# A change to a kernel

A Trainium2 kernel in raw Bass. Each change is traced through the code before it is run; then its result is given, and at the end why.

## The inputs

From the reference program:

~~~python
D_MODEL = 1024
BATCH = 1
SEQ = 512
DEPTH = 2
CHUNK = 64
N_MIXERS = 2
N_RWKV = (DEPTH + 1) // 2
N_MLSTM = DEPTH // 2
EPS = 1e-6
NEG = -1e30
RW_HEAD = 64
RW_HEADS = D_MODEL // RW_HEAD
LORA_W = 64
LORA_A = 64
LORA_G = 160
RW_SEGS = (D_MODEL, LORA_W, D_MODEL, D_MODEL, LORA_A, LORA_G)
RW_IN = sum(RW_SEGS)
GN_EPS = 64e-5
ML_HEADS = 8
ML_QK = D_MODEL // 2 // ML_HEADS
ML_V = D_MODEL // ML_HEADS
ML_QKW = 2 * ML_HEADS * ML_QK
ML_VW = ML_HEADS * ML_V
ML_IN = ML_QKW + 2 * ML_VW + 2 * ML_HEADS
CONV_W = 4
GATE_CAP = 15.0
D_FF = -(-(8 * D_MODEL) // (3 * 256)) * 256
N_RET_LAYERS = (DEPTH + 1) // 2
N_MLA_LAYERS = DEPTH // 2
ROPE_BASE = 10000.0
NORM_EPS = 1e-6
RET_HEADS = 4
RET_QK_DIM = D_MODEL // RET_HEADS
RET_V_DIM = 2 * RET_QK_DIM
RET_WIDTH = RET_HEADS * RET_V_DIM
RET_CHUNK = 128
MLA_HEADS = 16
MLA_NOPE = 128
MLA_ROPE = 64
MLA_V = 128
Q_LORA = 3 * D_MODEL // 4
KV_LORA = D_MODEL // 4
MLA_WIDTH = MLA_HEADS * MLA_V
Q_BLOCK = 128
PLE_DIM = 256
def setup_inputs(seed=0):
    out = dict(first_inputs(seed))
    for name, value in second_inputs(seed + 1).items():
        if name != "x":
            out[name + "_2"] = value
    return out
def setup_inputs(seed=0):
    import zlib
    import numpy as np
    out = dict(_drawn_inputs(seed))
    spreads = {}
    factors = {'rw_w2': 8.0,
     'rw_a0': 7.294,
     'rw_k_k': 6.302,
     'rw_k_a': 4.843,
     'rw_gn_w': 5.672,
     'rw_gn_b': 7.45,
     'ml_conv_b': 8.0,
     'ml_b_i': 23.401,
     'ml_hn_w': 4.421,
     'post_norm_g_2': 2.753,
     'ret_gn_g_2': 3.352,
     'mla_q_norm_g_2': 5.86,
     'mla_kv_norm_g_2': 3.603}
    for name, (base, spread) in spreads.items():
        noise = np.random.default_rng([zlib.crc32(name.encode()), seed]).standard_normal(out[name].shape)
        drawn = base * np.exp(spread * noise) if base else spread * noise
        out[name] = __import__('jax').numpy.asarray(drawn.astype(out[name].dtype))
    for name, factor in factors.items():
        out[name] = (out[name] * factor).astype(out[name].dtype)
    return out
~~~

## The kernel

This version passes the check below. Parts that the changes do not touch are left out, as marked.

~~~python
from contextlib import ExitStack
import numpy as np
import concourse.bass as bass
from concourse import mybir
F32 = mybir.dt.float32
F32R = mybir.dt.float32r
I32 = mybir.dt.int32
ALU = mybir.AluOpType
ACT = mybir.ActivationFunctionType
AX_X = mybir.AxisListType.X
P = 128
T = 512
D = 1024
KD = D // P
FF = 2816
KF = FF // P
EPS = 1e-6
GN_EPS = 64e-5
SLOT = 2048
SLOTS = 4
SBUF = 229344
LORA, LORA_G = 64, 160
HEAD = 64
ML_HEADS, ML_QK, ML_V, CONV_W, GATE_CAP = 8, 64, 128, 4, 15.0
RET_HEADS, RET_QK, RET_V = 4, 256, 512
MLA_HEADS, NOPE, ROPE, Q_LORA, KV_LORA, PLE = 16, 128, 64, 768, 256, 256
# ... lines 27 to 31 left out
    return out, at_
VEC, VEC_COLS = columns([
    ("ada_b", 96), ("mix", 6 * KD), ("w0", KD), ("a0", KD), ("k_k", KD), ("k_a", KD), ("r_k", KD),
# ... lines 35 to 41 stand in the diff
        self.sem, self.n = sem, 0
    def take(self, k):
        base = self.n
        self.n += k
        return base
# ... lines 47 to 60 left out
class Chip:
    def __init__(self, nc, ctx, io):
        self.nc, self.ctx, self.io = nc, ctx, io
        self.tallies = {}
        self.top = (nc.sbuf_base + 31) // 32 * 32
# ... lines 66 to 70 left out
        self.x_offset = self.top
# ... lines 72 to 74 left out
        self.ring = self.keep("ring", [P, SLOTS, SLOT])
        self.ring_low = self.over("ring_low", [P, SLOTS, SLOT], F32R, ring_offset)
        self.ones = self.keep("ones", [P, P])
        self.ident = self.keep("ident", [P, P])
# ... lines 79 to 85 left out
        self.gn_eps = self.keep("gn_eps", [P, 1])
        self.bank = [ctx.enter_context(nc.psum_tensor(f"bank{n}", [P, 512], F32)) for n in range(8)]
        self.w_full = [self.sem(f"w_full{s}") for s in range(SLOTS)]
# ... lines 89 to 93 left out
        self.w_high = self.over("w_high", [P, 2, SLOT], F32R, self.limit)
# ... lines 95 to 98 left out
    def k(self, name):
        a, b = CONST[name]
        return self.const[:, a:b]
# ... lines 102 to 108 left out
        self.top = self.floor
# ... lines 110 to 117 left out
    def keep(self, name, shape, dt=F32):
        size = 1
        for n in shape[1:]:
            size *= n
        self.names += 1
        t = self.nc.alloc_sbuf_tensor_at(f"{name}_{self.names}", shape, dt, offset=self.top)
        self.top += (size * 4 + 31) // 32 * 32
        assert self.top <= self.limit, (name, self.top)
        return t
    def over(self, name, shape, dt, offset):
        self.names += 1
        return self.nc.alloc_sbuf_tensor_at(f"{name}_{self.names}", shape, dt, offset=offset)
    def keep_pair(self, name, shape):
        offset = self.top
# ... lines 132 to 144 left out
    def keep_warm(self, pe, n):
        for _ in range(n):
            pe.matmul(self.bank[7][:, 0:P], self.ident[:, :], self.ones[:, :], start=True, stop=True)
    def slot(self, b, kt):
        return self.ring[:, b % SLOTS, 0:(SLOT // kt) * kt].rearrange("p (k n) -> p k n", k=kt)
    def wait_block(self, pe, b, i=0):
        pe.wait_ge(self.w_full[b % SLOTS], 16 * (b // SLOTS + 1) + 16 * i)
# ... lines 152 to 157 left out
    def pe_features(self, pe, b0, u0, n, kt, rhs, before=None, split=None):
        cols = 2 * P
        def split_body(i, s):
            split.wait(pe, b0 + s, i)
            self.wait_pair(pe, u0 + s, i)
            parts = split.parts(b0 + s, kt, cols)
# ... lines 164 to 184 left out
    def pe_first(self, pe, b, u, kt, rhs, before, split):
        split.wait(pe, b)
        self.wait_pair(pe, u)
        parts = split.parts(b, kt, 2 * P)
# ... lines 189 to 195 left out
    def pe_tokens(self, pe, b0, u0, n, kt, lhs, before=None, split=None):
        cols = 2 * P
# ... lines 198 to 228 left out
    def pe_long(self, pe, b0, u0, tiles, halves, kt, rhs, before=None, split=None):
        per = 2 * halves
# ... lines 231 to 260 left out
    (w_high, w_low), (x_high, x_low) = parts, moving
# ... lines 262 to 264 left out
class Split:
    def __init__(self, chip, b0, n, offset=None):
        self.c, self.b0, self.prefetched, self.swapped = chip, b0, False, False
        self.high_buf = chip.w_high if offset is None else chip.over("w_high", [P, 2, SLOT], F32R, offset)
        self.rounded, self.rest = (Step(chip, name, n, chip.tally(f"{name}{chip.phase % 2}"))
                                   for name in ("w_rounded", "w_rest"))
    def high(self, act, b, i=0, cols=SLOT, behind=None):
        self.c.wait_block(act, b, i)
        if behind is not None:
            act.wait_ge(self.c.gemm_done, 2 * (behind + 1))
        elif b - self.b0 >= 2 or self.prefetched or not isinstance(i, int):
            act.wait_ge(self.c.gemm_done, 2 * (b - 1) + 8 * i)
        act.activation(self.high_buf[:, b % 2, 0:cols], self.c.ring[:, b % SLOTS, 0:cols], ACT.Copy)\
           .then_inc(self.rounded.sem, 1)
    def place(self, b):
        n = b - self.b0
        return 1 - n if self.swapped and n < 2 else n
    def low(self, pool, b, i=0, cols=SLOT):
        pool.wait_ge(self.rounded.sem, self.rounded.of(self.place(b)) + 4 * i)
        pool.tensor_tensor(self.c.ring_low[:, b % SLOTS, 0:cols], self.c.ring[:, b % SLOTS, 0:cols],
                           self.high_buf[:, b % 2, 0:cols].bitcast(F32), ALU.subtract).then_inc(self.rest.sem, 1)
    def wait(self, pe, b, i=0):
        pe.wait_ge(self.rest.sem, self.rest.of(self.place(b)) + 4 * i)
    def parts(self, b, kt, cols):
        return [a[:, 0:kt * cols].rearrange("p (k n) -> p k n", k=kt)
                for a in (self.high_buf[:, b % 2, :], self.c.ring_low[:, b % SLOTS, :])]
class Norm:
    def __init__(self, chip, src, dst, tiles, gain, shift=None, bank=4, rstd=None, squares=None,
                 high=None, low=None, rooted=False):
        self.rooted = rooted
        self.high, self.low = high, low
        self.sq = squares or dst
        self.c, self.src, self.dst, self.tiles = chip, src, dst, tiles
        self.gain, self.shift, self.bank = gain, shift, chip.bank[bank]
# ... lines 299 to 345 left out
        sem = self.scaled[0] if self.shift or self.high else self.normed[0]
        def rest(k):
            dve.wait_ge(self.rounded[0], self.rounded[1] + k + 1)
            high = self.high(k).bitcast(F32)
            if self.shift:
                dve.scalar_tensor_tensor(out=self.low(k), in0=self.dst(k), scalar=self.shift(k), in1=high,
                                         op0=ALU.add, op1=ALU.subtract).then_inc(self.normed[0], 1)
            else:
                dve.tensor_tensor(self.low(k), self.dst(k), high, ALU.subtract).then_inc(self.normed[0], 1)
# ... lines 355 to 364 left out
    def wait(self, eng, k):
        eng.wait_ge(self.normed[0], self.normed[1] + k + 1)
class Step:
    def __init__(self, chip, name, results, tally=None):
        tally = tally or chip.step_tally()
        self.name, self.sem, self.base = name, tally.sem, tally.take(results)
    def of(self, k):
        return self.base + k + 1
# ... lines 373 to 375 left out
        self.sem = tally.sem
# ... lines 377 to 379 left out
        self.split, self.b0, self.norm = split, b0, norm
        split.prefetched = True
        chip.entries[chip.phase] = self
# ... lines 383 to 385 left out
        self.sq = chip.over("tail_squares", [P, 2, T], F32, offset)
        self.acc = chip.over("tail_sum", [P, T], F32, offset + 8 * T)
        self.cols = chip.over("tail_cols", [P, T // P], F32, offset + 12 * T)
        self.rstd = chip.bank[5]
        self.squared, self.added = Step(chip, "tail_squared", KD), Step(chip, "tail_added", KD - 2)
        self.mean, self.root, self.inverse, self.spread = (Step(chip, "tail_" + n, 1)
                                                           for n in ("mean", "root", "inverse", "spread"))
        chip.tail = self
# ... lines 394 to 447 left out
class RawEntry:
    def __init__(self, chip, split, b0, gain, high, low):
        self.split, self.b0, self.gain, self.high, self.low = split, b0, gain, high, low
        self.rounded, self.rest = (Step(chip, name, KD, chip.tally(f"{name}{chip.phase % 2}"))
                                   for name in ("entry_rounded", "entry_rest"))
        split.prefetched = True
        chip.entries[chip.phase] = self
    def parts(self, k):
        return self.high(k), self.low(k)
    def wait(self, pe, k):
        pe.wait_ge(self.rest.sem, self.rest.of(k))
class RawTail:
# ... lines 460 to 463 left out
        self.sq = chip.over("tail_squares", [P, n, 2, T], F32, offset + 4 * n * T)
        self.squared, self.added = Step(chip, "tail_squared", n * KD), Step(chip, "tail_added", n * (KD - 2))
        self.mean = Step(chip, "tail_mean", n)
        chip.tail = self
    def next(self):
        return self.c.entries[self.phase + 1]
    def tile_scalar(self, act, n):
        nxt, S = self.next(), len(self.scales)
        self.ready(act, n)
        act.activation(nxt.high(n), self.c.x[:, n, :], ACT.Copy, scale=nxt.gain(n)).then_inc(nxt.rounded.sem, 1)
        for i, scale in enumerate(self.scales):
            if n >= 3:
                act.wait_ge(self.added.sem, self.added.of(S * (n - 3) + i))
            act.activation(self.sq[:, i, n % 2, :] if n else self.acc[:, i, :], self.c.x[:, n, :], ACT.Square,
                           scale=scale(n)).then_inc(self.squared.sem, 1)
    def tile_vector(self, dve, n):
        nxt, S = self.next(), len(self.scales)
        dve.wait_ge(nxt.rounded.sem, nxt.rounded.of(n))
        dve.scalar_tensor_tensor(out=nxt.low(n), in0=self.c.x[:, n, :], scalar=nxt.gain(n),
                                 in1=nxt.high(n).bitcast(F32), op0=ALU.mult, op1=ALU.subtract)\
           .then_inc(nxt.rest.sem, 1)
# ... lines 485 to 492 left out
        S = len(self.scales)
# ... lines 494 to 523 left out
CHUNK = 64
NC_ = T // CHUNK
SEGS = ("r", "k", "v", "w", "a", "g")
MIX_ROW = {"r": 0, "w": 1, "k": 2, "v": 3, "a": 4, "g": 5}
class Rwkv:
    def __init__(self, chip):
        size = 4 * KD * T
        self.r_offset, self.k_offset, self.v_offset = chip.top, chip.top + size, chip.top + 2 * size
# ... lines 532 to 534 left out
        self.r, self.k, self.v, self.cum, self.nkk, self.kb = (self.all[:, n, :, :] for n in range(6))
        self.bsum = chip.keep("rw_bsum", [P, T])
        self.sgl = chip.keep("rw_sgl", [P, 2, T])
# ... lines 538 to 546 stand in the diff
    for h in range(2):
        mm = pe.matmul(out[h * HEAD:(h + 1) * HEAD, :], chip.ident[g, col + h:col + h + 1].to_broadcast([32, HEAD]),
                       rows[g, :], start=True, stop=True)
    return mm
def rwkv_project(chip):
    chip.limit = SBUF
# ... lines 553 to 578 left out
    b_wa, b_g, b_l, b_v = (chip.take_blocks(n) for n in (1, 1, 1, 4))
    u_r, u_k, u_wa, u_g, u_l, u_v = (chip.take_groups(n) for n in (4, 4, 1, 1, KD, 4))
    split = Split(chip, b_r, 6, offset=f.cum_offset)
# ... lines 582 to 586 left out
    squared, mean, root, inverse = (Step(chip, "rw_norm", n) for n in (KD, 1, 1, 1))
    unit, shift_mm, shift = Step(chip, "rw_unit", KD), Step(chip, "rw_shift_mm", 4), Step(chip, "rw_shift", 4)
    summed, scale, normed = Step(chip, "rw_summed", 8), Step(chip, "rw_scale", 4), Step(chip, "rw_normed", KD)
    part, mixed = Step(chip, "rw_part", 6 * KD), Step(chip, "rw_mixed", 6 * KD)
    x_rounded, x_rest = Step(chip, "rw_mix_rounded", 3 * KD), Step(chip, "rw_mix_rest", 3 * KD)
    first_done, low = Step(chip, "rw_first_done", 4), Step(chip, "rw_low", 2)
# ... lines 593 to 596 left out
    cum, bsum, bcopy = Step(chip, "rw_cumsum", KD), Step(chip, "rw_bsum", 2), Step(chip, "rw_bsum_copied", 1)
# ... lines 598 to 604 left out
    def tensor(pe):
# ... lines 606 to 630 left out
        parts = [[a[:, n, :].rearrange("p (k n) -> p k n", k=KD) for a in (w_first_high, w_first_low)]
# ... lines 632 to 706 left out
    def scalar(act):
# ... lines 708 to 801 left out
        for n in range(KD):
# ... lines 803 to 808 left out
            act.activation(sigma(n), chip.pair(u)[0][:, :], ACT.Sigmoid,
                           bias=chip.v("w0")[:, n:n + 1]).then_inc(chip.pair_free[u % 2], 1)
            act.activation(f.kb[:, n, :], chip.pair(u)[1][:, :], ACT.Sigmoid,
                           bias=chip.v("a0")[:, n:n + 1]).then_inc(chip.pair_free[u % 2], 1)
# ... lines 813 to 820 left out
    def vector(dve):
# ... lines 822 to 846 left out
        def rest(s, k):
            dve.wait_ge(x_rounded.sem, x_rounded.of(rounds[s] * KD + k))
            dve.tensor_tensor(xs_low[s][:, k, :], raw[s][:, k, :], xs_high[s][:, k, :].bitcast(F32), ALU.subtract)\
               .then_inc(x_rest.sem, 1)
# ... lines 851 to 894 left out
        for n in range(KD):
            evicted(dve, u_l + n, 0)
            dve.tensor_tensor_scan(f.cum[:, n, :], chip.k("chunk_keep"), sigma(n), 0.0, ALU.mult, ALU.add)\
               .then_inc(cum.sem, 1)
# ... lines 899 to 914 left out
    def gpsimd(pool):
        for n in range(2):
            pool.wait_ge(first_rounded.sem, first_rounded.of(n))
            pool.tensor_tensor(w_first_low[:, n, :], w_first[:, n, :], w_first_high[:, n, :].bitcast(F32),
                               ALU.subtract).then_inc(first_rest.sem, 1)
# ... lines 920 to 939 left out
class PerPair:
    def __init__(self, chip, name, per, pairs=KD):
        self.per = per
        self.step = Step(chip, "ch_" + name, per * pairs)
        self.sem = self.step.sem
    def wait(self, eng, p, k=None):
        eng.wait_ge(self.sem, self.step.of(p * self.per + (self.per - 1 if k is None else k)))
def rwkv_chunks(chip):
    f = chip.rwkv
    nc = chip.nc
    NS = 2 * (NC_ // 2)
    half_pairs = KD // 2
    low_top = chip.top
    chip.top = chip.x_offset
    SC = [chip.keep("scores_0", [P, 2, NC_, 3 * CHUNK])]
    bk = chip.keep("keys", [P, NC_, 2 * CHUNK])
    assert chip.top <= chip.x_offset + KD * T * 4
    chip.top = low_top
    SC.append(chip.keep("scores_1", [P, 2, NC_, 3 * CHUNK]))
# ... lines 959 to 975 stand in the diff
        return PerPair(chip, name, n, pairs)
    cleared = Step(chip, "ch_cleared", 3)
    grown, kept, keyed = per("grown", 2), per("kept", 1), per("keyed", 4)
    s_mm, masked = per("s_mm", 4), per("masked", 4)
    bk_mm, bk_out = per("bk_mm", 2), per("bk_out", 2)
    av_mm, a_out, v_out = per("av_mm", 2), per("a_out", 1), per("v_out", 3)
    r_mm, r_out = per("r_mm", 2), per("r_out", 2)
    level = per("level", 4)
# ... lines 984 to 988 left out
    x1_mm, x1_out, y1_mm, y1_out = per("x1_mm", 2), per("x1_out", 2), per("y1_mm", 2), per("y1_out", 2)
    y2_mm, y2_out = per("y2_mm", 2), per("y2_out", 2)
    wu_mm, u_out, w_out = per("wu_mm", 4), per("u_out", 4), per("w_out", 4)
    no_mm, n_out, o_out = per("no_mm", 2), per("n_out", 1), per("o_out", 1)
    gr_mm, g_out, r_add = per("gr_mm", 2), per("g_out", 2), per("r_add", 2)
# ... lines 994 to 1001 stand in the diff
    g1_in, g1_sum = per("g1_in", 16, 2), per("g1_sum", 1, 4)
    ada_in, ada_sum = per("ada_in", 16), per("ada_sum", 2)
    ada_biased, ada_one_plus = Step(chip, "ada_biased", 1), Step(chip, "ada_one_plus", 1)
    def rows(h):
        return slice(64 * h, 64 * h + 64)
    def bank(n, w):
        return chip.bank[n][:, :].rearrange("p (q w) -> p q w", w=w)
    def systems(buf, p):
        return buf[:, p, :].rearrange("p (s n) -> p s n", n=CHUNK)
    def chunk(c):
        return slice(c * CHUNK, (c + 1) * CHUNK)
# ... lines 1013 to 1016 left out
    def tensor(pe):
# ... lines 1018 to 1039 left out
                    mm.then_inc(bk_mm.sem, 1)
        def rows_and_values(p):
            for n in range(4):
# ... lines 1043 to 1052 stand in the diff
            first, second = 4 + 2 * part, 5 + 2 * part
            for n in range(4):
                for par in range(2):
# ... lines 1056 to 1061 left out
        def first_product(q):
            X = XY[q % 2]
            inv_in.wait(pe, q)
            level.wait(pe, q, 1)
# ... lines 1066 to 1071 left out
        def results(q):
# ... lines 1073 to 1076 left out
            if q == KD - 1:
                gated.wait(pe, 1)
# ... lines 1079 to 1082 left out
            if q >= KD - 2:
                gated.wait(pe, 2 * (q - KD + 2))
# ... lines 1085 to 1109 left out
        for p in range(-1, KD + 2):
# ... lines 1111 to 1156 left out
            if B:
                x1_out.wait(pe, q)
                level.wait(pe, q, 3)
# ... lines 1160 to 1188 left out
        for c in range(1, NC_):
            S = (X1, Y1)[(c - 1) % 2]
            for g in range(2):
                u = 2 * c + g
                state.wait(pe, u - 2)
                if c < NC_ - 1:
                    for n in range(half_pairs):
                        for h in range(2):
                            p = half_pairs * g + n
# ... lines 1198 to 1204 stand in the diff
                        p = half_pairs * g + n
                        mm = pe.matmul(bank(2 + g, CHUNK)[rows(h), n, :], S[rows(h), p, :],
                                       f.r[rows(h), p, chunk(c)], start=True, stop=True)
                mm.then_inc(os_mm.sem, 1)
            if c <= 4:
# ... lines 1210 to 1215 stand in the diff
        def grow(p):
            cum = systems(f.cum, p)
# ... lines 1218 to 1220 left out
            act.activation(e[:, :, 1:CHUNK + 1], cum, ACT.Exp, scale=-KAPPA).then_inc(grown.sem, 1)
            act.activation(en[:, :, :], cum, ACT.Exp, scale=KAPPA).then_inc(grown.sem, 1)
            grown.wait(act, p, 0)
            act.activation(ends[:, p, :], e[:, :, CHUNK], ACT.Copy).then_inc(kept.sem, 1)
# ... lines 1225 to 1233 left out
        for p in range(-1, KD + 2):
# ... lines 1235 to 1245 left out
            if C:
# ... lines 1247 to 1260 left out
                act.activation(systems(f.nkk, o), bank(1, CHUNK), ACT.Copy).then_inc(o_out.sem, 1)
# ... lines 1262 to 1269 left out
            if A:
# ... lines 1271 to 1286 left out
                act.activation(V[0:64, 1:NC_:2, :, :], v_[0:64, :, :, :], ACT.Copy).then_inc(v_out.sem, 1)
                act.activation(V[64:P, 2:NC_:2, :, :], v_[64:P, 0:3, :, :], ACT.Copy).then_inc(v_out.sem, 1)
# ... lines 1289 to 1294 left out
            if A:
                for par in range(2):
                    r_mm.wait(act, n, par)
                    act.activation(systems(f.k, n)[rows(par), :, :], bank(1 - par, CHUNK)[rows(par), :, :], ACT.Copy)\
# ... lines 1299 to 1313 stand in the diff
        dve.memset(e[:, :, 0:1], 1.0).then_inc(cleared.sem, 1)
        dve.wait_ge(cleared.sem, cleared.of(2))
# ... lines 1316 to 1391 left out
        def gated_tile(n, first):
            gate_out.wait(dve, n)
            biased.wait(dve, n)
            dve.tensor_tensor(f.v[:, n, :], chip.bank[first + 1][:, :], f.v[:, n, :], ALU.mult).then_inc(gated.sem, 1)
# ... lines 1396 to 1440 left out
                g1_row(3)
        def decay_of(g, c):
# ... lines 1443 to 1448 stand in the diff
        wu_mm.wait(dve, KD - 1)
        for g in range(2):
            dve.tensor_tensor(part(X1, g), f.k[:, half_pairs * g:half_pairs * (g + 1), chunk(0)], decay_of(g, 0),
                              ALU.mult).then_inc(state.sem, 1)
        for c in range(1, NC_ - 1):
            new = (X1, Y1)[c % 2]
            for g in range(2):
                u = 2 * c + g
                base.wait(dve, u - 2)
# ... lines 1458 to 1461 left out
                if c > 1:
                    os_mm.wait(dve, u - 4)
                dve.tensor_tensor(part(new, g), part(Tm, g), decay_of(g, c), ALU.mult).then_inc(state.sem, 1)
# ... lines 1465 to 1474 stand in the diff
            if p >= 2:
                t1_mm.wait(pool, p - 2)
            for n, dst in enumerate((Lm[p % 2], systems(f.kb, p))):
                for par in range(2):
                    pool.tensor_tensor(dst[rows(par), :, :], scores_of(p, par)[:, :, 2 * CHUNK:3 * CHUNK],
                                       chip.k("levels")[rows(par), n * CHUNK:(n + 1) * CHUNK].unsqueeze(1)
                                       .to_broadcast([64, NS, CHUNK]), ALU.mult).then_inc(level.sem, 1)
                    level.wait(pool, p, 2 * n + par)
        o_out.wait(pool, KD - 1)
        r_add.wait(pool, KD - 1)
        for g in range(2):
# ... lines 1486 to 1503 stand in the diff
        r = f.r[:, half_pairs * g:half_pairs * (g + 1), chunk(c)]
        pool.tensor_tensor(r, r, f.nkk[:, half_pairs * g:half_pairs * (g + 1), chunk(c)], ALU.add)\
            .then_inc(summed.sem, 1)
# ... lines 1507 to 1560 left out
        g1_sum.wait(sp, 3)
    diagonal = Step(chip, "ch_diagonal", 1)
    return tensor, scalar, vector, gpsimd, sync
# ... lines 1564 to 1607 stand in the diff
                mm = three(pe, chip.pair(u_o + m // 2)[m % 2][:, :], parts[m // 2], k, slice(m % 2 * P, (m % 2 + 1) * P),
# ... lines 1609 to 1637 stand in the diff
        for n in range(4, KD - 1):
# ... lines 1639 to 1679 stand in the diff
        dve.wait_ge(g1_sum.sem, g1_sum.of(KD // 2 - 1))
        ada_finish(chip, dve, 2 * KD, 3 * KD, ada_biased, ada_one_plus)
        dve.wait_ge(ada_biased.sem, ada_biased.of(0))
        dve.wait_ge(x_back.sem, x_back.landed)
        residual(chip, dve, b_o, u_o, lambda n: chip.mod[:, 16 + n:17 + n], tail)
    chip.floor = chip.base_floor
# ... lines 1686 to 1696 left out
def ffn(chip, layer):
# ... lines 1698 to 1714 left out
    split = Split(chip, b0, KF + 2 * KD)
# ... lines 1716 to 1732 left out
    gated, product = Step(chip, "ffn_gated", KF), Step(chip, "ffn_product", KF)
    rounded, rest = Step(chip, "ffn_rounded", KF), Step(chip, "ffn_rest", KF)
    def tensor(pe):
        chip.pe_first(pe, b0, u0, KD, lambda k: (h_high[:, k, :], h_low[:, k, :]), lambda k: norm.wait(pe, k), split)
        chip.pe_features(pe, b0 + 1, u0 + 1, KF - 1, KD, lambda k: (h_high[:, k, :], h_low[:, k, :]), split=split)
        chip.pe_long(pe, b1, u1, KD, 2, KF // 2, lambda k: (hid_high[:, k, :], hid_low[:, k, :]), split=split,
                     before=lambda k: pe.wait_ge(rest.sem, rest.of(k)))
        tail.tensor(pe)
    def scalar(act):
        def gate(i, s):
            chip.wait_tile(act, b0 + s, 0, i)
            act.activation(silu[:, (u0 + s) % 2, :], chip.pair(u0 + s)[0][:, :], ACT.Silu)\
               .then_inc(gated.sem, 1)
            act.wait_ge(product.sem, product.of(s) + 4 * i)
            act.activation(at(hid_high, 4 * i + s), one(prod[:, s % 2, :]), ACT.Copy).then_inc(rounded.sem, 1)
            split.high(act, b0 + s + 2, i)
# ... lines 1749 to 1817 left out
def mlstm(chip):
# ... lines 1819 to 1821 left out
    W = ML_V + 1
# ... lines 1823 to 1828 left out
    z_low = chip.over("z_low", [P, KD, T], F32R, og_offset)
    m_offset = chip.top
    m_all = chip.keep("m_all", [P, H, T])
    z_high = chip.over("z_high", [P, KD, T], F32R, m_offset)
# ... lines 1833 to 1839 left out
    cols = chip.keep("token_cols", [P, 7, ST, 1])
    rows = chip.keep("gate_rows", [40, 5, T])
# ... lines 1842 to 1850 left out
    b_g, u_g = chip.take_blocks(1), chip.take_groups(1)
    b_v, u_v = chip.take_blocks(4), chip.take_groups(4)
    b_o, u_o = chip.take_blocks(4), chip.take_groups(4)
    b_w, u_w = chip.take_blocks(4), chip.take_groups(4)
    split = Split(chip, b_qk, 17)
# ... lines 1856 to 1858 left out
    gate, gate_v = Step(chip, "ml_gate", 5), Step(chip, "ml_gate_v", 5)
# ... lines 1860 to 1864 left out
    sq, den, power, factor = Step(chip, "ml_sq", ST * H), Step(chip, "ml_den", 5 * H), Step(chip, "ml_pow", 2 * H), \
# ... lines 1866 to 1868 left out
    z_mul, z_rounded, z_ready = Step(chip, "ml_z_product", H), Step(chip, "ml_z_rounded", H), Step(chip, "ml_z", H)
# ... lines 1870 to 1882 left out
        def parts(k):
            return h_high[:, k, :], h_low[:, k, :]
# ... lines 1885 to 2036 left out
        act.activation(lf, lf, ACT.Exp, scale=-GATE_CAP).then_inc(gate.sem, 1)
        act.wait_ge(gate.sem, gate.of(3))
        act.activation(lf, lf, ACT.Ln, bias=chip.ones[32:32 + H, 0:1]).then_inc(gate.sem, 1)
# ... lines 2040 to 2151 left out
        ms, dn, rd, q, root, fac = (cols[:, n, :, :] for n in range(6))
# ... lines 2153 to 2254 left out
    def __init__(self, chip, column, tables_first=False):
        self.chip, self.column = chip, column
# ... lines 2257 to 2294 left out
    def wait(self, eng):
        eng.wait_ge(self.ready.sem, self.ready.of(0))
class Post:
    def __init__(self, chip, y, split, b0, u0):
        self.y, self.split, self.b0, self.u0 = y, split, b0, u0
        chip.post, self.chip, self.phase = self, chip, chip.phase
    def next(self):
        return self.chip.entries[self.phase + 1]
def retention(chip):
    ST, RH = T // P, RET_HEADS
    VT = RET_V // P
# ... lines 2306 to 2309 left out
    z_high = chip.over("z_high", [P, 2 * KD, T], F32R, h_offset)
    z_offset = chip.top
    z = chip.keep("z", [P, 2 * KD, T])
    z_low = chip.over("z_low", [P, 2 * KD, T], F32R, z_offset)
# ... lines 2314 to 2325 left out
    sq = chip.over("o_squared", [P, VT, T], F32, turn_offset)
# ... lines 2327 to 2329 left out
    before = chip.tail
    b_g, u_g = chip.take_blocks(8), chip.take_groups(8)
    heads = [(chip.take_blocks(4), chip.take_groups(4)) for _ in range(RH)]
    b_o, u_o = chip.take_blocks(8), chip.take_groups(4)
    split = Split(chip, b_g, b_o + 8 - b_g)
    entry = RawEntry(chip, split, b_g, lambda n: chip.fold[:, n:n + 1], lambda n: h_high[:, n, :],
                     lambda n: h_low[:, n, :])
    both, roots, inverse = Step(chip, "ret_both", 1), Step(chip, "ret_in_root", 2), Step(chip, "ret_inverse", 2)
    gated, normed, trig = Step(chip, "ret_gated", 16), Step(chip, "ret_normed", KD), Step(chip, "ret_trig", 2)
# ... lines 2339 to 2347 left out
    o_mm, sq_done, ms_mm = Step(chip, "ret_o", RH * VT), Step(chip, "ret_sq", RH * VT), Step(chip, "ret_ms", RH)
# ... lines 2349 to 2753 left out
        def low(k):
            dve.wait_ge(self.rounded.sem, self.rounded.of(k))
            dve.tensor_tensor(self.x_low[:, k, :], x[:, k, :], self.x_high[:, k, :].bitcast(F32), ALU.subtract)\
               .then_inc(self.rest.sem, 1)
# ... lines 2758 to 2767 left out
    def wait(self, pe, k):
        pe.wait_ge(self.rest.sem, self.rest.of(k))
# ... lines 2770 to 2787 left out
        def parts(k):
            return x_high[:, k, :], x_low[:, k, :]
# ... lines 2790 to 2823 left out
def mla(chip):
    ST, H = T // P, MLA_HEADS
    SCALE = float(NOPE + ROPE) ** -0.5
    QT, CT = Q_LORA // P, KV_LORA // P
# ... lines 2828 to 3011 left out
        def gate(n):
            if n % 2:
                split.high(act, b_g + n // 2 + 2, cols=SLOT if n < H - 4 else QT * 2 * P)
            act.wait_ge(gated.sem, gated.of(n))
            act.activation(z[:, n, :], z[:, n, :], ACT.Silu).then_inc(silu.sem, 1)
# ... lines 3017 to 3113 left out
        def gate(n):
            u = u_g + n // 2
            chip.wait_tile(dve, b_g + n // 2, n % 2)
            dve.tensor_tensor(z[:, n, :], chip.pair(u)[n % 2][:, :], rho[:, :], ALU.mult).then_inc(gated.sem, 1)
            dve.wait_ge(gated.sem, gated.of(n))
            dve.sem_inc(chip.pair_free[u % 2], 1)
# ... lines 3120 to 3141 left out
            def rest(n):
                g = u + 1 + n // 2
                dve.wait_ge(raised.sem, raised.of(12 * qt + n))
                if n < 4:
                    dve.scalar_tensor_tensor(out=qn_low[:, n, :], in0=chip.pair(g)[n % 2][:, :], scalar=SCALE,
                                             in1=qn_high[:, n, :].bitcast(F32), op0=ALU.mult, op1=ALU.subtract)\
                       .then_inc(raised_rest.sem, 1)
                else:
                    dve.tensor_tensor(kn_low[:, n - 4, :], chip.pair(g)[n % 2][:, :],
                                      kn_high[:, n - 4, :].bitcast(F32), ALU.subtract).then_inc(raised_rest.sem, 1)
                dve.wait_ge(raised_rest.sem, raised_rest.of(8 * qt + n))
                dve.sem_inc(chip.pair_free[g % 2], 1)
# ... lines 3154 to 3227 left out
def block_trunk(nc, io, phases):
    with ExitStack() as ctx:
# ... lines 3230 to 3286 left out
        def _(pool):
            pool.memset(chip.ident[:, :], 0.0).then_inc(const_ready, 1)
            pool.wait_ge(const_ready, CONSTS - 1)
            pool.affine_select(out=chip.ident[:, :], in_=chip.ident[:, :], compare_op=ALU.not_equal, fill=1.0,
                               base=0, pattern=[[-1, P]], channel_multiplier=1).then_inc(const_ready, 1)
# ... lines 3292 to 3347 left out
def stream_mla(i):
# ... lines 3349 to 3356 left out
    for n in range(0, MLA_HEADS, 4):
        halves = [uq[:, n:n + 4, NOPE + 32 * a:NOPE + 32 * a + 32].reshape(Q_LORA, P) for a in range(2)]
# ... lines 3359 to 3368 left out
def vectors(i):
    conv = tiles(i["ml_conv_w"][0])
    gate = np.zeros((P, 2), np.float32)
    gate[:ML_HEADS, 0], gate[32:32 + ML_HEADS, 1] = i["ml_b_i"][0], i["ml_b_f"][0]
    parts = {
# ... lines 3374 to 3383 left out
def constants():
    out = np.zeros((P, CONST_COLS), np.float32)
    p, q = np.arange(P)[:, None], np.arange(P)[None, :]
# ... lines 3387 to 3393 stand in the diff
        "levels": np.concatenate([(s // (2 * m) == u // (2 * m)) & (s // m % 2 == 0) & (u // m % 2 == 1)
                                  for m in (16, 32)], 1),
        "later": np.where(q > p, np.float32(-1e30), np.float32(0)), "inv_freq": INV_FREQ}
# ... lines 3397 to 3399 left out
_E = np.float32(10000.0)
INV_FREQ = np.stack([_E ** (-np.arange(128, dtype=np.float32) / np.float32(128)),
                     np.tile(_E ** (-np.arange(32, dtype=np.float32) / np.float32(32)), 4)], 1).astype(np.float32)
# ... lines 3403 to 3444 left out
~~~

## The check

Each version is built for the chip and then run in the instruction-level simulator with its race detector on. The run must end, and the outputs must be finite and agree with the reference within bounds. A version can fail by a data race, a semaphore race, a deadlock, NaN or inf, wrong values, a read of memory that it has not written, or a refusal by the build. The simulator fills memory that was never written with NaN and refuses most reads of bytes that still belong to an earlier tile.

## Change 1, to the kernel above

~~~diff
--- before.py
+++ after.py
@@ -35,7 +35,7 @@
     ("gn_w", KD), ("gn_b", KD), ("conv_w", CONV_W * KD), ("conv_b", KD), ("hn_w", KD), ("gate_b", 2),
     ("final_w", KD), ("c", KD), ("pre_g", 2 * KD), ("post_g", 2 * KD), ("ret_gn", 16), ("q_g", 6), ("kv_g", 2)])
 CONST, CONST_COLS = columns([
-    ("block_ones", P), ("head_groups", 64), ("chunk_keep", T), ("causal", P), ("levels", P), ("later", P),
+    ("centring", P), ("head_groups", 64), ("chunk_keep", T), ("causal", P), ("levels", P), ("later", P),
     ("inv_freq", 2)])
 class Tally:
     def __init__(self, sem):
@@ -538,9 +538,9 @@
         chip.floor = chip.top
 def head_group(n):
     return slice(32 * (n % 4), 32 * (n % 4) + 32)
-def sum_heads(chip, pe, out, n, products):
+def sum_heads(chip, pe, out, n, products, cols=slice(0, T)):
     a = n // 4
-    return pe.matmul(out[head_group(n), :], chip.k("head_groups")[:, 32 * a:32 * a + 32], products,
+    return pe.matmul(out[head_group(n), cols], chip.k("head_groups")[:, 32 * a:32 * a + 32], products,
                      start=(a == 0), stop=(a == 1))
 def spread_heads(chip, pe, out, n, rows):
     g, col = head_group(n), 32 * (n % 4) + 2 * (n // 4)
@@ -959,17 +959,20 @@
     UV = [chip.keep(f"u_v_{n}", [P, NC_, 2, CHUNK]) for n in range(2)]
     ada_slot = chip.over("ada_slot", [P, SLOT], F32, chip.ring_offset)
     spare = chip.ring_offset + 4 * SLOT
+    W = chip.keep("w_rows", [P, NS, CHUNK])
+    X1, Y1, Tm = (chip.keep(n, [P, NS, CHUNK]) for n in ("inv", "inv_t", "step_t"))
+    ends = chip.keep("chunk_decay", [P, KD, NC_])
+    assert chip.top <= SBUF - 8 * SLOT
     SC.append(chip.over("scores_2", [P, 2, NC_, 3 * CHUNK], F32, spare))
     UV.append(chip.over("u_v_2", [P, NC_, 2, CHUNK], F32, spare + 24 * NC_ * CHUNK))
-    W = chip.keep("w_rows", [P, NS, CHUNK])
     e, en = chip.keep("decay", [P, NC_, CHUNK + 1]), chip.keep("growth", [P, NC_, CHUNK])
     XY = [chip.keep("inverse_16", [P, 2, NS, CHUNK]),
           chip.over("inverse_16", [P, 2, NS, CHUNK], F32, spare + 32 * NC_ * CHUNK)]
-    X1, Y1, Tm, Lm0 = (chip.keep(n, [P, NS, CHUNK]) for n in ("inv", "inv_t", "step_t", "level"))
+    Lm0 = chip.keep("level", [P, NS, CHUNK])
     Lm = [Lm0, chip.over("level", [P, NS, CHUNK], F32, spare + 40 * NC_ * CHUNK)]
     low_t, sub = chip.keep("block_rows", [64, 272]), chip.keep("block_inverse", [64, 2, 272])
     prod_, half = chip.keep("block_product", [64, 512]), chip.keep("block_half", [64, 8, 8])
-    ends = chip.keep("chunk_decay", [P, KD, NC_])
+    f.sq = chip.over("sq", [P, KD, T], F32, chip.x_offset)
     lt_dram = nc.dram_tensor("scratch_rows", (2, 8, CHUNK + 1, CHUNK), F32, kind="Internal").ap()
     xy_dram = nc.dram_tensor("scratch_inverse", (2, 2, 8, CHUNK + 1, CHUNK), F32, kind="Internal").ap()
     def per(name, n, pairs=KD):
@@ -994,8 +997,11 @@
     US = 2 * (NC_ - 1)
     gs_mm, os_mm = per("state_mm", 1, US - 2), per("state_out_mm", 1, US)
     base, grew, state = per("state_base", 1, US - 2), per("state_grew", 1, US - 2), per("state", 1, US)
-    os_out, summed = per("state_out", 1, US), per("state_summed", 1, US + 2)
+    os_out, summed, late = per("state_out", 1, US - 4), per("state_summed", 1, US - 2), per("state_late", 1, 4)
+    f.sq_done = per("state_square", 1, NC_ - 1)
     b_g = chip.take_blocks(1)
+    b_o = b_g + 1
+    f.o_rounded, f.o_rest = Step(chip, "rw_o_rounded", 2), Step(chip, "rw_o_rest", 8)
     gate_mm, spread_mm, bonus = per("gate_mm", 1), per("bonus_spread", 1), per("bonus", 1)
     gate_out, biased, gated = per("gate_out", 1), per("bonus_biased", 1), per("bonus_gated", 1)
     g1_slot = chip.over("g1_weights", [P, 2, D], F32, chip.ring_offset)
@@ -1043,10 +1049,10 @@
                 mm = pe.transpose(chip.bank[4][:, n * P:(n + 1) * P], f.nkk[:, p, n * P:(n + 1) * P], chip.ident[:, :])
             mm.then_inc(av_mm.sem, 1)
             for n in range(3):
-                pe.transpose(chip.bank[5][:, n * P:(n + 1) * P], f.v[:, p, CHUNK + n * P:CHUNK + (n + 1) * P],
-                             chip.ident[:, :])
-            pe.matmul(chip.bank[5][0:64, 3 * P:], f.v[:, p, chunk(7)], chip.ident[:, :], start=True, stop=True)
-            pe.matmul(chip.bank[5][64:P, 3 * P:], f.v[:, p, chunk(0)], chip.ident[:, :], start=True, stop=True)\
+                pe.matmul(chip.bank[5][:, n * P:(n + 1) * P], f.v[:, p, CHUNK + n * P:CHUNK + (n + 1) * P],
+                          chip.k("centring"), start=True, stop=True)
+            pe.matmul(chip.bank[5][0:64, 3 * P:], f.v[:, p, chunk(7)], chip.k("centring"), start=True, stop=True)
+            pe.matmul(chip.bank[5][64:P, 3 * P:], f.v[:, p, chunk(0)], chip.k("centring"), start=True, stop=True)\
               .then_inc(av_mm.sem, 1)
         def outer(p, part):
             h = part
@@ -1198,7 +1204,9 @@
                             mm = pe.matmul(bank(g, CHUNK)[rows(h), n, :], f.kb[rows(h), p, chunk(c)],
                                            S[rows(h), p, :], start=True, stop=True)
                     mm.then_inc(gs_mm.sem, 1)
-                if c > 1:
+                if c == NC_ - 1:
+                    late.wait(pe, g)
+                elif c > 1:
                     os_out.wait(pe, u - 4)
                 for n in range(half_pairs):
                     for h in range(2):
@@ -1210,6 +1218,11 @@
                 if c > 1:
                     gated.wait(pe, c + 1)
                 gate_tile(3 + c, 4 + 2 * (c % 2))
+            if c in (5, 6):
+                gated.wait(pe, 6)
+                f.sq_done.wait(pe, 3)
+                for n in range(3 * (c - 5), 3 * (c - 4)):
+                    sum_heads(chip, pe, chip.bank[6], n, f.sq[:, n, 0:T // 2], slice(0, T // 2))
         pe.sem_inc(chip.gemm_done, 2)
     def scalar(act):
         act.wait_ge(cleared.sem, cleared.of(2))
@@ -1299,15 +1312,28 @@
                        .then_inc(r_out.sem, 1)
             if p == KD:
                 gate_tile(2, 0)
+        def o_high(s):
+            chip.wait_block(act, b_o + s)
+            act.activation(chip.w_high[:, (b_o + s) % 2, :], chip.ring[:, (b_o + s) % SLOTS, :], ACT.Copy)\
+               .then_inc(f.o_rounded.sem, 1)
+        o_high(0)
         gate_tile(3, 4)
         for c in range(1, NC_):
             for g in range(2):
                 u = 2 * c + g
-                os_mm.wait(act, u - 2)
-                act.activation(f.r[:, half_pairs * g:half_pairs * (g + 1), chunk(c)],
-                               bank(2 + g, CHUNK)[:, 0:half_pairs, :], ACT.Copy).then_inc(os_out.sem, 1)
+                if c < NC_ - 2:
+                    os_mm.wait(act, u - 2)
+                    act.activation(f.r[:, half_pairs * g:half_pairs * (g + 1), chunk(c)],
+                                   bank(2 + g, CHUNK)[:, 0:half_pairs, :], ACT.Copy).then_inc(os_out.sem, 1)
+            if c < NC_ - 1:
+                summed.wait(act, 2 * c - 1)
+            else:
+                late.wait(act, 1)
+            act.activation(f.sq[:, :, chunk(c - 1)], f.r[:, :, chunk(c - 1)], ACT.Square).then_inc(f.sq_done.sem, 1)
             if c <= 4:
                 gate_tile(3 + c, 4 + 2 * (c % 2))
+            if c == 1:
+                o_high(1)
     def vector(dve):
         dve.memset(XY[0][:, :, :, :], 0.0).then_inc(cleared.sem, 1)
         dve.memset(sub[:, :, :], 0.0).then_inc(cleared.sem, 1)
@@ -1443,6 +1469,19 @@
             return ends[:, half_pairs * g:half_pairs * (g + 1), c:c + 1].to_broadcast([P, half_pairs, CHUNK])
         def part(buf, g):
             return buf[:, half_pairs * g:half_pairs * (g + 1), :]
+        def o_low(n):
+            s, part_ = (b_o + n // 4) % SLOTS, slice(n % 4 * 512, (n % 4 + 1) * 512)
+            dve.wait_ge(f.o_rounded.sem, f.o_rounded.of(n // 4))
+            dve.tensor_tensor(chip.ring_low[:, s, part_], chip.ring[:, s, part_],
+                              chip.w_high[:, (b_o + n // 4) % 2, part_].bitcast(F32), ALU.subtract)\
+               .then_inc(f.o_rest.sem, 1)
+        def collect_late(c):
+            for g in range(2):
+                os_mm.wait(dve, 2 * c + g - 2)
+                dve.tensor_tensor(f.r[:, half_pairs * g:half_pairs * (g + 1), chunk(c)],
+                                  bank(2 + g, CHUNK)[:, 0:half_pairs, :],
+                                  f.nkk[:, half_pairs * g:half_pairs * (g + 1), chunk(c)], ALU.add)\
+                   .then_inc(late.sem, 1)
         bonus_tile(3, 4)
         kept.wait(dve, KD - 1)
         n_out.wait(dve, KD - 1)
@@ -1465,10 +1504,14 @@
             if c == 1:
                 gated_tile(3, 4)
             if c <= 4:
+                o_low(2 * c - 2)
                 bonus_tile(3 + c, 4 + 2 * (c % 2))
+                o_low(2 * c - 1)
                 gated_tile(3 + c, 4 + 2 * (c % 2))
+        collect_late(NC_ - 2)
         ada_sum.wait(dve, KD - 1)
         ada_finish(chip, dve, 3 * KD, 5 * KD, ada_biased, ada_one_plus)
+        collect_late(NC_ - 1)
     def gpsimd(pool):
         for p in range(KD):
             masked.wait(pool, p)
@@ -1486,18 +1529,15 @@
             pool.tensor_copy(f.r[:, half_pairs * g:half_pairs * (g + 1), chunk(0)],
                              f.nkk[:, half_pairs * g:half_pairs * (g + 1), chunk(0)]).then_inc(summed.sem, 1)
         y2_mm.wait(pool, KD - 1)
-        for c in range(1, NC_):
+        for c in range(1, NC_ - 1):
             for g in range(2):
                 u = 2 * c + g
                 here = slice(half_pairs * g, half_pairs * (g + 1))
-                if c < NC_ - 1:
-                    state.wait(pool, u - 2)
-                    pool.tensor_tensor(Tm[:, here, :], (X1, Y1)[(c - 1) % 2][:, here, :], f.k[:, here, chunk(c)],
-                                       ALU.add).then_inc(base.sem, 1)
+                state.wait(pool, u - 2)
+                pool.tensor_tensor(Tm[:, here, :], (X1, Y1)[(c - 1) % 2][:, here, :], f.k[:, here, chunk(c)],
+                                   ALU.add).then_inc(base.sem, 1)
                 if c > 1:
                     collect(pool, u - 2)
-        for g in range(2):
-            collect(pool, 2 * (NC_ - 1) + g)
     def collect(pool, u):
         c, g = u // 2, u % 2
         os_out.wait(pool, u - 2)
@@ -1564,44 +1604,47 @@
 def rwkv_output(chip):
     chip.limit = SBUF - 8 * SLOT
     f = chip.rwkv
-    sq = chip.keep("sq", [P, 4, T])
     rows = chip.keep("gn_rows", [P, T])
     b_o, u_o = chip.take_blocks(4), chip.take_groups(4)
     z, scaled = f.k, f.v
     z_high = chip.over("z_high", [P, KD, T], F32R, f.nkk_offset)
     z_low = chip.over("z_low", [P, KD, T], F32R, f.v_offset)
-    split, split_last = Split(chip, b_o, 2), Split(chip, b_o + 2, 2, offset=f.r_offset)
+    split_last = Split(chip, b_o + 2, 2, offset=f.r_offset)
     tail = Tail(chip, f.kb_offset, u_o)
     x_back, g1_in = Load(chip), Load(chip)
     g1 = chip.keep("g1_weights", [P, KD // 2, D])
     g1_sum = Step(chip, "rw_g1_sum", KD // 2)
     ada_biased, ada_one_plus = Step(chip, "ada_biased", 1), Step(chip, "ada_one_plus", 0)
-    mean_mm, centred, sq_done = Step(chip, "rw_mean", KD), Step(chip, "rw_centred", KD), Step(chip, "rw_sq", KD)
-    var_mm, root, inverse = Step(chip, "rw_var", KD), Step(chip, "rw_root", 1), Step(chip, "rw_inverse", 1)
-    with_gate_dve, with_gate_pool = Step(chip, "rw_with_gate_dve", 4), Step(chip, "rw_with_gate_pool", 4)
+    sq_done, var_mm = Step(chip, "rw_sq", 1), Step(chip, "rw_var", 2)
+    root, inverse = Step(chip, "rw_root", 2), Step(chip, "rw_inverse", 2)
+    with_gate = Step(chip, "rw_with_gate", KD)
     spread, unit, gated = Step(chip, "rw_spread", KD), Step(chip, "rw_unit", KD), Step(chip, "rw_gated", KD)
     z_rounded, z_rest = Step(chip, "rw_z_rounded", KD), Step(chip, "rw_z_rest", KD)
     spread_bank = (4, 5, 7, 6)
+    halves = (slice(0, T // 2), slice(T // 2, T))
     def tensor(pe):
-        for n in range(KD + 2):
-            if n < KD:
-                if n >= 2:
-                    pe.wait_ge(centred.sem, centred.of(n - 2))
-                pe.matmul(chip.bank[4 + n % 2][:, :], chip.k("block_ones"), f.r[:, n, :], start=True, stop=True)\
-                  .then_inc(mean_mm.sem, 1)
-            if n >= 2:
-                pe.wait_ge(sq_done.sem, sq_done.of(n - 2))
-                sum_heads(chip, pe, chip.bank[6], n - 2, sq[:, (n - 2) % 4, :]).then_inc(var_mm.sem, 1)
-        pe.wait_ge(centred.sem, centred.of(KD - 1))
-        pe.wait_ge(inverse.sem, inverse.of(0))
+        for n in range(6, KD):
+            mm = sum_heads(chip, pe, chip.bank[6], n, f.sq[:, n, 0:T // 2], slice(0, T // 2))
+        mm.then_inc(var_mm.sem, 1)
         for n in range(KD):
+            sum_heads(chip, pe, chip.bank[5], n, f.sq[:, n, T // 2:T - CHUNK], slice(T // 2, T - CHUNK))
+        pe.wait_ge(sq_done.sem, sq_done.of(0))
+        for n in range(KD):
+            mm = sum_heads(chip, pe, chip.bank[5], n, f.sq[:, n, T - CHUNK:T], slice(T - CHUNK, T))
+        mm.then_inc(var_mm.sem, 1)
+        chip.keep_warm(pe, 12)
+        def spread_tile(n):
             if n >= 4:
                 pe.wait_ge(unit.sem, unit.of(n - 4))
             spread_heads(chip, pe, chip.bank[spread_bank[n % 4]][:, :], n, rows).then_inc(spread.sem, 1)
+        pe.wait_ge(inverse.sem, inverse.of(1))
+        for n in range(4):
+            spread_tile(n)
         for s in range(2):
-            split.wait(pe, b_o + s)
+            pe.wait_ge(f.o_rest.sem, f.o_rest.of(4 * s + 3))
             chip.wait_pair(pe, u_o + s)
-        parts = [split.parts(b_o + s, KD, 2 * P) for s in range(2)]
+        parts = [[a[:, :].rearrange("p (k n) -> p k n", k=KD)
+                  for a in (chip.w_high[:, (b_o + s) % 2, :], chip.ring_low[:, (b_o + s) % SLOTS, :])] for s in range(2)]
         for k in range(KD):
             pe.wait_ge(z_rest.sem, z_rest.of(k))
             for m in range(4):
@@ -1609,29 +1652,25 @@
                            (z_high[:, k, :], z_low[:, k, :]), k == 0, k == KD - 1)
                 if k == KD - 1:
                     mm.then_inc(chip.gemm_done, 1)
+            if k + 4 < KD:
+                spread_tile(k + 4)
         chip.pe_features(pe, b_o + 2, u_o + 2, 2, KD, lambda k: (z_high[:, k, :], z_low[:, k, :]), split=split_last)
         tail.tensor(pe)
     def scalar(act):
+        last = slice(T - CHUNK, T)
+        act.activation(f.sq[:, :, last], f.r[:, :, last], ACT.Square).then_inc(sq_done.sem, 1)
         act.dma_start(g1[:, :, :], chip.io["gains"][0, 0, 1]).then_inc(g1_in.sem, 16)
+        for n, cols in enumerate(halves):
+            act.wait_ge(var_mm.sem, var_mm.of(n))
+            act.activation(rows[:, cols], chip.bank[6 - n][:, cols], ACT.Sqrt, bias=chip.gn_eps[:, :], scale=1.0 / HEAD)\
+               .then_inc(root.sem, 1)
         act.dma_start(chip.x[:, :, :], chip.io["x"].rearrange("(k p) t -> p k t", p=P)).then_inc(x_back.sem, 16)
-        split.high(act, b_o)
-        for n in range(KD):
-            act.wait_ge(centred.sem, centred.of(n))
-            if n >= 4:
-                act.wait_ge(var_mm.sem, var_mm.of(n - 4))
-            act.activation(sq[:, n % 4, :], f.r[:, n, :], ACT.Square).then_inc(sq_done.sem, 1)
-        act.wait_ge(var_mm.sem, var_mm.of(KD - 1))
-        act.activation(rows[:, :], chip.bank[6][:, :], ACT.Sqrt, bias=chip.gn_eps[:, :], scale=1.0 / HEAD)\
-           .then_inc(root.sem, 1)
-        split.high(act, b_o + 1)
         for n in range(KD):
             act.wait_ge(gated.sem, gated.of(n))
             act.activation(z_high[:, n, :], z[:, n, :], ACT.Copy).then_inc(z_rounded.sem, 1)
-            if n == 3:
-                act.wait_ge(with_gate_dve.sem, with_gate_dve.of(3))
-                act.wait_ge(with_gate_pool.sem, with_gate_pool.of(3))
-                split_last.high(act, b_o + 2)
-        split_last.high(act, b_o + 3)
+            if n in (4, 5):
+                act.wait_ge(with_gate.sem, with_gate.of(KD - 1))
+                split_last.high(act, b_o + n - 2)
         for n in range(4):
             tail.square(act, n)
         tail.next().split.high(act, tail.next().b0)
@@ -1639,41 +1678,31 @@
             tail.square(act, n)
         tail.scalar(act)
     def gpsimd(pool):
-        split.low(pool, b_o)
-        for n in range(4, KD):
-            pool.wait_ge(sq_done.sem, sq_done.of(n))
-            pool.tensor_tensor(z[:, n, :], f.r[:, n, :], f.cum[:, n, :], ALU.mult).then_inc(with_gate_pool.sem, 1)
-        split.low(pool, b_o + 1)
-        for n in range(KD):
-            pool.wait_ge(z_rounded.sem, z_rounded.of(n))
-            pool.tensor_tensor(z_low[:, n, :], z[:, n, :], z_high[:, n, :].bitcast(F32), ALU.subtract)\
-                .then_inc(z_rest.sem, 1)
-        split_last.low(pool, b_o + 2)
-        split_last.low(pool, b_o + 3)
         tail.gpsimd(pool)
     def vector(dve):
-        def with_gate(n):
-            dve.tensor_tensor(z[:, n, :], f.r[:, n, :], f.cum[:, n, :], ALU.mult).then_inc(with_gate_dve.sem, 1)
-        for n in range(KD):
-            dve.wait_ge(mean_mm.sem, mean_mm.of(n))
-            dve.scalar_tensor_tensor(out=f.r[:, n, :], in0=chip.bank[4 + n % 2][:, :], scalar=-1.0 / HEAD,
-                                     in1=f.r[:, n, :], op0=ALU.mult, op1=ALU.add).then_inc(centred.sem, 1)
-        dve.wait_ge(centred.sem, centred.of(2))
-        for n in range(3):
-            with_gate(n)
-        dve.wait_ge(root.sem, root.of(0))
-        dve.reciprocal(rows[:, :], rows[:, :]).then_inc(inverse.sem, 1)
-        with_gate(3)
+        def gate(n):
+            dve.tensor_tensor(z[:, n, :], f.r[:, n, :], f.cum[:, n, :], ALU.mult).then_inc(with_gate.sem, 1)
+        for n in range(4):
+            gate(n)
+        for n, cols in enumerate(halves):
+            dve.wait_ge(root.sem, root.of(n))
+            dve.reciprocal(rows[:, cols], rows[:, cols]).then_inc(inverse.sem, 1)
+        def rest(n):
+            dve.wait_ge(z_rounded.sem, z_rounded.of(n))
+            dve.tensor_tensor(z_low[:, n, :], z[:, n, :], z_high[:, n, :].bitcast(F32), ALU.subtract)\
+               .then_inc(z_rest.sem, 1)
         for n in range(KD):
             dve.wait_ge(spread.sem, spread.of(n))
-            if n < 4:
-                dve.wait_ge(with_gate_dve.sem, with_gate_dve.of(n))
-            else:
-                dve.wait_ge(with_gate_pool.sem, with_gate_pool.of(n - 4))
+            dve.wait_ge(with_gate.sem, with_gate.of(n))
             dve.tensor_tensor(z[:, n, :], chip.bank[spread_bank[n % 4]][:, :], z[:, n, :], ALU.mult)\
                .then_inc(unit.sem, 1)
             dve.wait_ge(unit.sem, unit.of(n))
             dve.tensor_tensor(z[:, n, :], z[:, n, :], scaled[:, n, :], ALU.add).then_inc(gated.sem, 1)
+            if n < 4:
+                gate(4 + n)
+            rest(n)
+        split_last.low(dve, b_o + 2)
+        split_last.low(dve, b_o + 3)
         dve.wait_ge(g1_in.sem, g1_in.landed)
         for n in range(KD // 2):
             ada_tile(chip, dve, g1[:, n, :], 2 * KD + KD // 2 + n).then_inc(g1_sum.sem, 1)
@@ -3387,7 +3416,7 @@
     s, t, same = p % 64, q % 64, p // 64 == q // 64
     u = t[:, :64]
     made = {
-        "block_ones": same,
+        "centring": (p == q) - same / np.float32(HEAD),
         "head_groups": np.concatenate([np.arange(32)[None, :] == 2 * n + p // 64 for n in range(2)], 1),
         "chunk_keep": np.broadcast_to(np.arange(T) % CHUNK != 0, (P, T)),
         "causal": np.concatenate([s <= u, s < u], 1),
~~~

### Trace

1. Hunks in order.
- Constant `block_ones` becomes `centring`, identity minus same-head/64. `sum_heads` gains `cols`.
- `rwkv_chunks` allocation: `W`, `X1`, `Y1`, `Tm`, `ends` move first. `f.sq` [P,8,512] lies over `chip.x_offset`.
- New counts, with US=14: `os_out` 10, `summed` 12, `late` 4, `sq_done` 7, `o_rounded` 2, `o_rest` 8.
- V transposes into bank 5 become matmuls with `centring`.
- PE state loop: `late.wait` at c=7; `sum_heads` into bank 6, columns 0:256, at c=5,6.
- ACT: `o_high` writes `w_high`; copies only for c<6; squares into `f.sq`.
- DVE: `o_low`, `collect_late`. Pool: loop cut to c=1..6.
- `rwkv_output`: variance in banks 6 and 5, two root halves, spreads interleaved with the output product, Pool work moved to DVE.

2. `sum_heads` flags. `a = n // 4`, `start=(a == 0)`, `head_group(n)` is quadrant n%4. Tile n starts a group in quadrant n%4 and tile n+4 adds to it. The Trainium skill, "PSUM — Partial Sum Buffer", states that a start matmul clears the written-bits of the bank on the quadrants it writes, leaving data in place. Does any other start land between n and n+4?
- Bank 6: c=5 runs n=0,1,2 (start, quadrants 0-2). c=6 runs n=3 (start), then n=4,5 (add, quadrants 0,1). The output phase runs n=6,7.
- In between, the printed state matmuls use `bank(g)` and `bank(2 + g)`, banks 0-3. The last `gate_tile` is c=4, tile 7, banks 4/5. Bank 6 was last used at c=3 by tile 6, and `gated.wait(pe, 6)` precedes the sums.
- Bank 5: columns 256:448 finish all eight matmuls before columns 448:512 start. The later starts clear bits only, so the first sums stay readable.
- `keep_warm` writes bank 7, and PE's spreads follow it in order.

3. Counts in the state loop.
- `os_mm`: c=1..7, index u-2 = 0..13. ACT copies for c=1..5 give `os_out` 0..9, ten in all.
- PE waits `os_out(u-4)` for c=2..6, indices 0..9. At c=7 it waits `late(g)`, the DVE read of bank 2+g for chunk 6. Each bank overwrite therefore follows its reader.
- Pool: two copies give `summed` 0,1. `collect(pool, u-2)` for u=4..13 handles u'=2..11, chunks 1..5, and waits `os_out(u'-2)` = 0..9. That gives `summed` 2..11, twelve in all.
- ACT's square of chunk c-1 waits `summed(2c-1)`: index 1 at c=1, 7 at c=4, 11 at c=6. At c=7, `late(1)` covers chunk 6. Seven squares match `sq_done`.
- `f.sq_done.wait(pe, 3)` covers chunks 0..3, columns 0:256, exactly what the sums read.

4. Can the new waits form a cycle? PE at c=5 needs square 3, issued by ACT at c=4, needing `summed(7)`. Pool issues that at u=9 after `state(7)` and `os_out(5)`, all from c≤4 work. `gated(6)` comes from DVE at c=3. `collect_late(6)` waits `os_mm` 10,11, issued by PE at c=6 before its c=7 wait. `collect_late(7)` sits behind `ada_sum` and waits `os_mm` 12,13, and nothing printed in this phase waits on `late` 2,3. `o_high(0)` waits `w_full` for block `b_o`; `o_low` 0..3 need `o_rounded(0)` and 4..7 (c=3,4) need `o_rounded(1)` from ACT's c=1. When `b_o` and `b_o+1` are loaded is decided in lines left out. No printed cycle.

5. Ring and `w_high` aliases. `ada_slot` occupies bytes 0..8192 of the ring. `spare` starts at 8192. `scores_2` takes 12288 bytes, `u_v_2` starts at +12288, `inverse_16` at +16384 and `level` at +20480 up to 22528, so slots 1..3 are borrowed. Block `b_o` is read only after `wait_block`; its slot number depends on `b_g`, which is left out.
`w_high` is 2·2048·4 = 16384 bytes at `self.limit`, matching `8 * SLOT`. The new assert keeps `X1`, `Y1`, `Tm`, `ends` below SBUF−16384. `e`, `en`, `XY[0]`, `Lm0`, `low_t`, `sub`, `prod_` and `half` come later and may overlap it. Is `o_high(0)` ordered after their last readers? `XY[q % 2]` for q=7 is the ring copy, so `XY[0]` and `Lm0` end at q=6. ACT's last trips wait on PE results of pair 7, which PE issues after those reads. The exact waits are in lines left out; nothing printed shows a conflict.

6. `f.sq` over `scores_0` (12288 bytes) and `keys` (4096 bytes), 16384 in all. The first square waits `summed(1)`. Pool issues that after `o_out.wait(pool, KD - 1)` and `r_add.wait(pool, KD - 1)`, results at the end of the last pair's chain. In the output phase, `x_back` overwrites the same bytes. It is issued after `act.wait_ge(var_mm.sem, var_mm.of(1))`, which the last `sum_heads` increments. The Trainium skill, "TensorE: Matmul & The Clock Gate", states that matmuls complete in program order, so every read of `f.sq` is finished by then.

7. Output phase waits.
- `var_mm(0)` releases the Sqrt of bank 6 while PE writes bank 5, a different bank.
- Spreads wait `inverse(1)`, which follows `root(1)`, so banks 5 and 6 are already read. `inverse(0)` is a lower count of the same DVE semaphore.
- Spread n≥4 waits `unit(n-4)`. `spread_tile(k+4)` follows `z_rest(k)`, which DVE issues in trip k. DVE trip 4 needs only PE's k=0 step.
- `with_gate`: gates 0..3, then 4..7 in trips 0..3, so index equals tile.
- `z_low` lies over `scaled`. `rest(n)` waits `z_rounded(n)`, which waits `gated(n)`, the last read of `scaled[:, n]`.
- `split_last.high` writes 16384 bytes over `f.r`. It waits `with_gate(7)`. ACT's own square of `f.r` finished earlier, through `sq_done`, `var_mm`, and ACT's wait on it. Blocks are `b_o+2` at n=4 and `b_o+3` at n=5.
- The square of chunk 7 and `gate(0)` read `f.r` written by `collect_late(7)`, and `z_high` overwrites `f.nkk`. The two reads of `f.r` depend on the phase boundary in `block_trunk`, which is left out.

8. Values and operands. `centring` is symmetric and block-diagonal by head, so vᵀ·C subtracts each head's mean over 64 channels. The state output is linear in V along the value channel, so centring V centres it. The bonus term uses `f.v` in SBUF, which stays uncentred. Operands are fp32 SBUF into PSUM with 128 columns. `collect_late` takes one PSUM input and one SBUF input on DVE. `o_low` and `rest` take two SBUF inputs, both starting at partition 0.

9. Weighing. Counts, PSUM groups and bank hand-overs close on printed lines. What stays open lies in unprinted code: ring load timing, and the readers under `w_high`. The riskiest printed new access is the bank 6 accumulation held open across two phases; `gated.wait(pe, 6)` closes it against the last DVE reader. The forecast is a pass, with a race on `w_high` as the main residual risk.

Verdict before the run: it passes the check (chance of passing: 62 in 100).

### Result

The version passed the check. It also gave the right result on a Trainium2 chip.

## Why change 1 passed

A near version failed with a data race:

~~~text
PsumBankConflict: PSUM bank conflict (core 0): Activation READ(bank6) and the earlier PE WRITE(bank6) both use PSUM bank 6, partitions 0-31, and nothing orders them: the earlier instruction is PE instruction #2525 and engine Activation is only synchronized with PE instructions through #2520.
Prior Instruction I-3846 :  PE Matmult out=[dt.float32@bank6_set+256:[[512, 32], [1, 192]]] in=[dt.float32@sq_59_107_set+2304:[[4096, 128], [1, 192]], dt.float32@const_9_57_set+160:[[1090, 128], [1, 32]]] start_tensor_calc=False stop_tensor_calc=True tile_size=(128, 32) tile_position=(0, 0) 
[cut]
~~~

From that version to this one:

~~~diff
--- before.py
+++ after.py
@@ -1628,8 +1628,8 @@
         mm.then_inc(var_mm.sem, 1)
         for n in range(KD):
-            sum_heads(chip, pe, chip.bank[6], n, f.sq[:, n, T // 2:T - CHUNK], slice(T // 2, T - CHUNK))
+            sum_heads(chip, pe, chip.bank[5], n, f.sq[:, n, T // 2:T - CHUNK], slice(T // 2, T - CHUNK))
         pe.wait_ge(sq_done.sem, sq_done.of(0))
         for n in range(KD):
-            mm = sum_heads(chip, pe, chip.bank[6], n, f.sq[:, n, T - CHUNK:T], slice(T - CHUNK, T))
+            mm = sum_heads(chip, pe, chip.bank[5], n, f.sq[:, n, T - CHUNK:T], slice(T - CHUNK, T))
         mm.then_inc(var_mm.sem, 1)
         chip.keep_warm(pe, 12)
@@ -1663,5 +1663,5 @@
         for n, cols in enumerate(halves):
             act.wait_ge(var_mm.sem, var_mm.of(n))
-            act.activation(rows[:, cols], chip.bank[6][:, cols], ACT.Sqrt, bias=chip.gn_eps[:, :], scale=1.0 / HEAD)\
+            act.activation(rows[:, cols], chip.bank[6 - n][:, cols], ACT.Sqrt, bias=chip.gn_eps[:, :], scale=1.0 / HEAD)\
                .then_inc(root.sem, 1)
         act.dma_start(chip.x[:, :, :], chip.io["x"].rearrange("(k p) t -> p k t", p=P)).then_inc(x_back.sem, 16)
~~~

The weakest place is the split of the variance into two halves in `rwkv_output`. `act.wait_ge(var_mm.sem, var_mm.of(n))` at n=0 orders ACT's Sqrt only after the two matmuls, n=6 and 7, that finish columns 0:256 of bank 6. PE carries straight on with the second half. The passing version sends those 16 `sum_heads` to `chip.bank[5]` and reads `chip.bank[6 - n][:, cols]`, so ACT reads bank 6 while PE writes bank 5. The read of bank 5 waits on `var_mm.of(1)`.

The near version kept both halves in bank 6. The message names I-3846: it writes `bank6_set+256`, 192 columns, partitions 0-31, as an accumulating matmul. Its input `sq_59_107_set+2304` is 4·512+256, so this is n=4 of the `T // 2:T - CHUNK` loop. ACT is synchronized only through #2520, and #2525 is five later, which fits n=0..4 following the `var_mm` increment. The ACT read is cut from the message, but the printed waits identify it as the first Sqrt: that read waits only on `var_mm.of(0)`, while the second waits on `var_mm.of(1)`, which comes after #2525.

The deciding rule comes from the Trainium skill, "PSUM — Partial Sum Buffer": two engines on one bank and quadrant at once collide even on disjoint columns, with status 1004 and wrong reads. The message agrees with it. The near version on a chip: not run.

The trace in hindsight. The forecast was right. Step 7 decided it: "`var_mm(0)` releases the Sqrt of bank 6 while PE writes bank 5, a different bank", exactly the hazard the near version hit. Step 9 still ranked the cross-phase bank 6 accumulation and `w_high` as the main risks instead. Step 2's placing of `gate_tile` banks, step 4's ring load timing, step 5's readers under `w_high`, step 6's last readers of `scores_0` and `keys`, and step 7's phase boundary rested on left-out lines. The pass under the race detector and the correct chip result settle those doubts for this run.

To carry over. When a PSUM result is split into column halves so that ACT or DVE can read the first half early, check that the PE matmuls issued after the releasing increment write a different bank or quadrant, or first wait for something that follows that read. Disjoint columns of the same bank and quadrant still collide.
